# A change to a kernel

A Trainium2 kernel in raw Bass. Each change is traced through the code before it is run; then its result is given, and at the end why.

## The inputs

From the reference program:

~~~python
D_MODEL = 1024
BATCH = 1
SEQ = 256
DEPTH = 2
DEC_BATCH = 8
DEC_SEQ = 4
PAST_LEN = 1024
PAGE_SIZE = 128
HEAD_DIM = 64
ROT_DIM = HEAD_DIM // 4
ROPE_THETA = 500000.0
NORM_EPS = 1e-6
SCALE = HEAD_DIM ** -0.5
NEG_INF = -1e30
TINY = 1e-30
FORCE = 1e9
DIL_PATTERNS = ((128, 1), (512, 4), (2048, 16))
N_DIL = len(DIL_PATTERNS)
A_HEADS = 8
A_KV = 2
A_REP = A_HEADS // A_KV
A_WIDTH = A_HEADS * HEAD_DIM
A_QBLOCK = 128
B_WIDTH = D_MODEL // 2
CONV_W = 3
C_HEADS = 8
C_KV = 2
C_REP = C_HEADS // C_KV
C_WIDTH = C_HEADS * HEAD_DIM
CMP_LEN = 32
CMP_STRIDE = 16
CMP_HIDDEN = 2 * HEAD_DIM
SLC_BLOCK = 64
SLC_TOP = 16
WIN_C = 512
BAND = 128
C_QBLOCK = 64
N_NSA_ROWS = 4
N_BRANCH = 3
IN_NAMES = tuple(n for n, _ in IN_SPLITS)
IN_OFFSETS = tuple(int(v) for v in np.cumsum([w for _, w in IN_SPLITS])[:-1])
N_IN = sum(w for _, w in IN_SPLITS)
kernel_name = 'hybrid_dilated_conv_nsa_decoder_step'
~~~

The reference program's inputs, by name, type and shape:

~~~text
x_prompt: float32 [1, 256, 1024]
x_sample: float32 [8, 4, 1024]
cache_dil1_kv: float32 [2, 8, 128, 2, 2, 64]
cache_dil4_kv: float32 [2, 8, 512, 2, 2, 64]
cache_dil16_kv: float32 [2, 8, 1024, 2, 2, 64]
cache_win_kv: float32 [2, 8, 512, 2, 2, 64]
state_conv: float32 [2, 8, 2, 512]
cache_nsa_kv: float32 [2, 80, 128, 4, 2, 64]
page_table: int32 [8, 8]
norm_g: float32 [2, 1024]
w_in: float32 [2, 1024, 9752]
conv_w: float32 [2, 3, 512]
cmp_pe_k: float32 [2, 32, 64]
cmp_pe_v: float32 [2, 32, 64]
cmp_wk1: float32 [2, 2048, 128]
cmp_wk2: float32 [2, 128, 64]
cmp_wv1: float32 [2, 2048, 128]
cmp_wv2: float32 [2, 128, 64]
w_up_a: float32 [2, 512, 1024]
w_up_b: float32 [2, 512, 1024]
w_up_c: float32 [2, 512, 1024]
w_out: float32 [2, 1024, 1024]
final_norm_g: float32 [1024]
~~~

## The kernel

This version passes the check below. Parts that the changes do not touch are left out, as marked.

~~~python
import concourse.bass as bass
from concourse import mybir
import collections
import numpy as np
FP32 = mybir.dt.float32
BF16 = mybir.dt.bfloat16
I32 = mybir.dt.int32
R32 = mybir.dt.float32r
ALU = mybir.AluOpType
ACT = mybir.ActivationFunctionType
AX = mybir.AxisListType
P = 128
D_MODEL = 1024
KT = D_MODEL // P
DEPTH = 2
SEQ = 256
REQ = 8
NEW = 4
NS = REQ * NEW
T = SEQ + NS
# ... lines 21 to 27 left out
HD = 64
HALF_ROT = 8
THETA = 500000.0
KV = 2
REP = 4
# ... lines 33 to 37 left out
WT = WIDTH // P
CMP_LEN, CMP_STRIDE, SLC = 32, 16, 64
NCP = (SEQ - CMP_LEN) // CMP_STRIDE + 1
NROW = (SEQ // 2 + 16) // 8
POS_ROW = SEQ // 2 // 8
# ... lines 43 to 48 left out
RB = REQ // HB
# ... lines 50 to 52 left out
KEYED = ("d1", "d4", "d16", "win", "slc")
NK = len(KEYED)
VW = NK * P
VCOL = {n: P * i for i, n in enumerate(KEYED)}
A_TYPES = ("d1", "d4", "d16")
FILLS_BANK = (("A", 0, REP - 1), ("A", 1, REP - 1), ("C", 1, REP - 1))
TILES = [("k", t) for t in KEYED] + [("cmp", 0), ("cmp", 1)] + [("q", t, r) for t in range(4) for r in range(REP)] + \
# ... lines 60 to 68 stand in the diff
S_SNEW = S_WNEW + NS
S_SLC = S_SNEW + NS
S_CMP = S_SLC + PAST
S_ALL = S_CMP + 64
MASK_COLS = dict(a=3 * 256, c=256, cmp0=256, cmp1=256, sd4=D4, smix0=MIX, smix1=MIX, swin=WIN,
                 smisc0=P, smisc1=P)
def mask_at():
    at, out = 0, {}
# ... lines 77 to 81 left out
    layer = 0
def of_layer(key, layer):
    return (Now.layer if layer is None else layer, key)
class Signal:
    def __init__(self, nc, name, keys, by=1):
        self.sem, self.by, self.name = nc.alloc_semaphore(name), by, name
# ... lines 88 to 90 left out
    def inc(self, key, layer=None):
        self.raised += 1
        assert self.place[of_layer(key, layer)] == self.raised, (self.name, key)
        return self.sem, self.by
    def at(self, key, layer=None):
        return self.sem, self.by * self.place[of_layer(key, layer)]
class Ring:
    def __init__(self, nc, name, keys, n, by=1, parts=lambda key: 1, free=True, first=0, given=(), restart=False,
# ... lines 99 to 101 left out
        self.full = [nc.alloc_semaphore(f"{name}{b}_full") for b in range(n)]
        self.free = [nc.alloc_semaphore(f"{name}{b}_free") for b in range(n)] if free else None
        self.released = set()
        self.slot, self.nth, self.fills, self.last = {}, {}, {}, {}
# ... lines 106 to 114 left out
    def buf(self, key, layer=None):
        return self.slot[of_layer(key, layer)]
    def fill(self, key, layer=None):
        return self.full[self.buf(key, layer)], self.by
    def is_full(self, key, layer=None):
        return self.full[self.buf(key, layer)], self.by * self.fills[of_layer(key, layer)]
# ... lines 121 to 127 left out
    def is_used(self, key, layer=None):
# ... lines 129 to 134 left out
def prompt_units():
    return [(br, qt, r) for br in "AC" for qt in range(2) for r in range(REP)]
FEATS = [("za", kt) for kt in range(WT)] + [("zc", kt) for kt in range(WT)] + \
        [(kind, kt) for kt in range(WT) for kind in ("h", "c", "b", "zb")]
def unit_types(u):
    br, qt, _ = u
    if br == "C":
        return [("slc", "win")]
    return [A_TYPES] if qt == 0 else [A_TYPES[0:2], A_TYPES[2:3]]
def unit_chunks(u):
    return [(t, kb) for types in unit_types(u) for t in types for kb in range(u[1] + 1)]
# ... lines 146 to 151 left out
def steps(layer):
    out = []
    def splits(item, *quarters):
        return [(kind, item, q) for q in quarters for kind in ("round", "split")]
    def of_tile(kind, n):
        return (kind, ("tok", n // 4) if n < len(TILES) else ("feat", 0), n % 4)
    def tile_splits(*places):
# ... lines 159 to 184 stand in the diff
    units, feats, late = prompt_units(), list(FEATS), []
    def next_feat():
        n = len(FEATS) - len(feats)
        step = [("feat",) + feats.pop(0)]
        return step + (splits(("feat", (n + 2) // 4), (n + 2) % 4) if n + 2 < len(FEATS) else []) + \
# ... lines 190 to 194 left out
    for i, u in enumerate(units):
        out.append(("score", u, 0))
        if i == 0:
            out.append(("gct",))
        if len(unit_types(u)) == 2:
            out += next_feat() + tail(i - 2) + [("score", u, 1)] + late
        else:
            out += (tail(i - 2) if u[0] == "C" else []) + [("exp", u)] + next_feat() + \
                (tail(i - 2) if u[0] == "A" else []) + late + [("scale", u)]
        late = []
        if i >= 2:
            out.append(("pv", units[i - 2]))
            if units[i - 2][0] == "A" and units[i - 2][2] == REP - 1:
# ... lines 208 to 248 left out
    for j, (fh, i) in enumerate(items):
        if j == 0:
            continue
# ... lines 252 to 261 left out
            if ahead < 6:
                out += splits(("up",) + items[ahead], q2)
    return [(layer, s) for s in out]
def start(layer, i):
    return [(layer, ("start", i))] + [(layer, ("square", i))] * (layer > 0)
# ... lines 267 to 274 stand in the diff
            out += [(layer, ("down", i // 4, i % 4))] + start(layer + 1, i)[::-1 if layer + 1 == DEPTH else 1]
            if 2 <= i < 6:
                out += [(layer, (kind, ("down", 1), i - 2)) for kind in ("round", "split")]
            elif i == 6 and layer + 1 < DEPTH:
                out += halves(layer + 1, 0) + halves(layer + 1, 1)
            elif i == 7 and layer + 1 < DEPTH:
                out.append((layer + 1, ("round", ("tok", 0), 2)))
    return out + [(DEPTH, ("root",)), (DEPTH, ("spread",))] + [(DEPTH, ("y", i)) for i in range(KT // 2)]
def trunk_program(nc, a, o):
    ALL = program_steps()
    STEPS = [s for layer, s in ALL if layer == 0]
# ... lines 286 to 289 left out
    of = lambda *kinds: [s for s in STEPS if s[0] in kinds]
# ... lines 291 to 293 left out
    def sb(name, shape, dt=FP32):
        place[name] = row_end[0]
        n = int(np.prod(shape[1:])) * (2 if dt == BF16 else 4)
        row_end[0] += -(-n // 32) * 32
        return nc.alloc_sbuf_tensor_at(name, shape, dt, offset=SBUF_BASE + place[name])
    def rounded(name, shape, tail="_r"):
# ... lines 300 to 338 left out
    w_gc = sb("w_gc", [P, KT, 32])
    gct = sb("gct", [P, 3, 24])
    oT = [sb(f"oT_{m}", [P, WT, T]) for m in "abc"]
    raw_q = [oT[0], oT[2], oT[1], oT[0]]
    raw_v = oT[2]
    qTA = long[:, 0:3 * REP * SEQ].rearrange("p (t r n) -> p t r n", t=3, r=REP)
    w1 = long[:, :].rearrange("p (k l n) -> p k l n", k=2, l=16)
    mT = long[:, 0:KT * T].rearrange("p (k n) -> p k n", k=KT)
    qTC = sb("qTC", [P, REP, SEQ])
    kT = sb("kT", [P, NK, SEQ])
    ktf = kT[:, :, :].rearrange("p t n -> p (t n)")
    kcr, kct = ktf[:, 0:256], ktf[:, 256:512]
    kTn = sb("kTn", [P, NK, NS])
# ... lines 352 to 359 left out
    PT = sb("PT", [P, 2, 768])
    swapped = PT[:, :, :].rearrange("p s n -> p (s n)")[:, 0:REP * T].rearrange("p (r n) -> p r n", r=REP)
# ... lines 362 to 386 left out
    ustart = sb("ustart", [P, WT, REQ, 2])
    conv_w = sb("conv_w", [P, WT, 3])
    tanh = sb("tanh", [P, 4, T])
    prod = sb("prod", [P, T])
    raw_k = [oT[1][:, 0:4, :], prod[:, :].unsqueeze(1)]
    w2 = sb("w2", [P, 2, HD])
    pe_c = sb("pe_c", [P, 2, 16])
# ... lines 394 to 397 left out
    def col(at, n=1):
# ... lines 399 to 417 left out
    for layer, s in ALL:
# ... lines 419 to 454 left out
    BIG = Ring(nc, "big", layered(big_keys), 3, by=16, free=False, first=2, given=[(0, ("tok", 0))], restart=True)
# ... lines 456 to 466 left out
    plain = big
# ... lines 468 to 494 left out
    def high_used_by(layer, k):
        for keys in (gate_keys, up_keys, split_keys):
            if k in keys and keys.index(k) >= 2:
                return layer, keys[keys.index(k) - 2]
# ... lines 499 to 501 left out
    page_keys = [("cmp", which, hb) for hb in range(HB) for which in range(2)] + \
        [("slc", 0, 1), ("slc", 0, 0), ("slc", 1, 0), ("slc", 1, 1)]
    PAGE_PLACES = [paged[0], paged[1], big[0], long]
    PAGE_SLOTS = {("cmp", 0, 0): 1, ("cmp", 1, 0): 0, ("cmp", 0, 1): 1, ("cmp", 1, 1): 0, ("slc", 0, 1): 2,
                  ("slc", 0, 0): 1, ("slc", 1, 0): 0, ("slc", 1, 1): 3}
# ... lines 507 to 509 left out
    PG = [Ring(nc, f"pages_{who}", layered(page_keys), 4, by=16, parts=lambda key, z=z: len(page_share(key, z)),
               free=False, slots=PAGE_SLOTS.get)
          for z, who in enumerate(("pool", "sp"))]
    def pgb(key):
        return PAGE_PLACES[PAGE_SLOTS[key]][:, :].rearrange("p (b g n) -> p b g n", b=RB, g=PAGES)
    sig = lambda name, keys, by=1: Signal(nc, name, layered(keys), by)
    layer_in = sig("layer_in", ["all"], 16 * 5)
    w1_in = sig("w1_in", ["all"], 16)
    x_rounded = Signal(nc, "x_rounded", all_of("start"))
    x_split = Signal(nc, "x_split", [z for z in all_of("start") if z[0] < DEPTH])
    squared = Signal(nc, "squared", all_of("square"))
# ... lines 521 to 527 stand in the diff
    o_split = sig("outputs_split", list(range(3)))
    ROPED = [s[1:] for s in of("rope")]
    roped = sig("roped", ROPED)
    paired = sig("raw_rows_paired", ["all"])
    tanh_done = sig("tanh_done", [s for s in of("feat") if s[1][0] == "z"])
    u_state = sig("conv_state_ready", ["all"])
    maxed = sig("max_ready", UNITS)
    expd = sig("probs_ready", UNITS)
    weighed = sig("weights_ready", [u for u in UNITS if u[0] == "C"])
    a_scaled = sig("mixer_a_probs_scaled", [u for u in UNITS if u[0] == "A"])
    c_scaled = sig("mixer_c_probs_scaled", [u for u in UNITS if u[0] == "C"])
    cmp_scaled = sig("cmp_probs_scaled", [0, 1])
    HIDDEN = [s for s in of("ghidt", "hid") if s[0] == "ghidt" or s[3:] == (0, 1)]
    hid_tanh = sig("hidden_tanh", HIDDEN)
    hid_done = sig("hidden_ready", HIDDEN)
    zeroed = sig("blocks_zeroed", ["all"])
    kc_done = sig("kc_roped", ["p", 0, 1])
    cexpd = sig("cmp_probs_ready", [0, 1])
    smaxed = sig("row_max_ready", [s[1:] for s in of("sexp")])
    sexpd = sig("row_probs_ready", [s[1:] for s in of("sexp")])
    cnormed = sig("cmp_probs_normed", [0, 1])
    so_done = sig("rows_out_ready", of("soA", "soC"))
    b_ready = sig("mixer_b_ready", list(range(WT)))
    o_rounded = sig("outputs_rounded", list(range(3)))
# ... lines 552 to 556 left out
    x_in = [nc.alloc_semaphore(f"x{i}_in") for i in range(KT // 2)]
    first_in = [nc.alloc_semaphore(f"first_weights{q}_in") for q in range(4)]
# ... lines 559 to 566 left out
        before = tanhs[i - 4]
# ... lines 568 to 577 left out
        before = PTR.before(key)
        return pt_used(*before) if before else (None, 0)
    def big_used(layer, key):
        kind = key[0]
# ... lines 582 to 593 left out
        kind, which, hb = key
# ... lines 595 to 618 left out
    def load_pages(queue, key, z, numbers, requests=range(RB)):
        kind, which, hb = key
        if key in page_keys[0:2]:
            queue.wait_ge(*big_used(Now.layer, split_keys[page_keys.index(key) - 2]))
        elif key == ("slc", 0, 1):
            queue.wait_ge(*big_used(Now.layer, ("kA", 1)))
        elif key == ("slc", 1, 1):
# ... lines 626 to 628 left out
        for i in page_share(key, z):
            b, g = divmod(i, PAGES)
            if b in requests:
                src = a["pool"][Now.layer, bass.ds(numbers[hb][i], 1), :, which + 2 * (kind == "slc"), :]
                queue.dma_start(pgb(key)[:, b, g, :], src.rearrange("a p n -> (a p) n")).then_inc(*PG[z].fill(key))
    with nc.Block() as block:
        @block.sync
        def _(sp):
            Now.layer = 0
            def load_x(i):
                sp.dma_start(x[:, 2 * i:2 * i + 2, :], a["x"][:, 2 * i:2 * i + 2, :]).then_inc(x_in[i], 16)
            def load_first(q):
                sp.dma_start(split_part(bigb(("tok", 0)), ("tok", 0), q), split_part(a["w_tok"][0, 0], ("tok", 0), q))\
                    .then_inc(first_in[q], 16)
# ... lines 643 to 649 stand in the diff
                load_first(q)
            for dst, src in CONSTS:
                sp.dma_start(dst, src).then_inc(const_in, 16)
            for layer in LAYERS:
                Now.layer = layer
                n_copies = 0
                copies = [(n, b) for n in ("dil1", "dil4", "dil16", "win") for b in range(REQ)]
                def copy_cache(name, b):
                    old, new = a["cache_" + name], o["kept_" + name]
                    n = old.shape[2]
                    src = old[layer, b, NEW:n, :].rearrange("n c -> (n c)").rearrange("(s e) -> s e", s=16)
                    dst = new[layer, b, 0:n - NEW, :].rearrange("n c -> (n c)").rearrange("(s e) -> s e", s=16)
                    sp.dma_start(dst, src).then_inc(copied, 16)
                for key in loads:
                    if (layer, key) == (0, ("feat", 0)):
                        numbers = page_numbers(sp, 1)
                    if key == ("vA", 0):
                        load_pages(sp, ("cmp", 0, 0), 1, numbers)
                    elif key == ("kA", 1):
                        load_pages(sp, ("cmp", 1, 0), 1, numbers)
                    elif key == ("vA", 1):
                        load_pages(sp, ("cmp", 0, 1), 1, numbers)
                    elif key == ("win", 1):
                        load_pages(sp, ("cmp", 1, 1), 1, numbers)
                    elif key == ("gate", 0, 0):
                        load_pages(sp, ("slc", 0, 1), 1, numbers)
                        load_pages(sp, ("slc", 0, 0), 1, numbers)
                        load_pages(sp, ("slc", 1, 1), 1, numbers, (0, 1))
                        sp.wait_ge(*pages_used(layer, ("slc", 0, 0)))
                    elif key == ("up", 0, 0):
                        load_pages(sp, ("slc", 1, 0), 1, numbers)
                        load_pages(sp, ("slc", 1, 1), 1, numbers, (2, 3))
                    elif key == ("gate", 0, 2):
# ... lines 683 to 695 stand in the diff
                    elif kind == "feat":
                        dst, src = buf[:, :], a["w_feat"][layer, key[1]]
                    elif kind == "kA":
                        dst, src = buf[:, 0:RB * 896], a["k_a"][layer, key[1]]
                    elif kind == "vA":
                        dst, src = buf[:, 0:RB * 896], a["v_a"][layer, key[1]]
                    elif kind == "win":
                        dst, src = buf[:, :], a["kv_win"][layer, key[1]]
                    elif kind == "gate":
                        dst, src = buf[:, :], a["w_gate"][layer, key[1], key[2]]
                    elif kind == "up":
                        dst, src = buf, a["w_up"][layer, key[1], key[2]]
# ... lines 708 to 713 stand in the diff
                    if n_copies < len(copies) and key not in (("tok", 0), ("tok", 1)):
                        for _ in range(3 if kind == "feat" else 2):
                            if n_copies < len(copies):
                                copy_cache(*copies[n_copies])
                                n_copies += 1
                assert n_copies == len(copies)
            for i in range(KT // 2):
                sp.wait_ge(y_ready, i + 1)
                sp.dma_start(o["y"][:, 2 * i:2 * i + 2, :], xnT[:, 2 * i:2 * i + 2, :]).then_inc(y_out, 16)
            sp.wait_ge(copied, 16 * DEPTH * len(copies))
# ... lines 724 to 730 stand in the diff
            def store(dst, src, done=stored_new):
                pool.dma_start(dst, src).then_inc(done, 16)
                return 1
            n_stores, n_new = 0, 0
# ... lines 735 to 742 stand in the diff
                    pool.wait_ge(*PJ.is_used(("proj", TILES.index(("cmp", 1)))))
                    n_stores += store(o["raw_rows"][layer], raw_cmp, stored)
                elif s == ("vturn", 0):
                    for j in (3, 0):
                        pool.wait_ge(*TR.is_used(("vturn", j)))
                    n_stores += store(o["values_prompt"][layer], v_prompt, stored)
                    n_new += store(o["values_new"][layer], v_new)
                elif k == "scale" and s[1][0] == "C":
                    u = s[1]
                    slot = UNITS.index(u) % 2
# ... lines 753 to 775 left out
        def _(pe):
            mm = nc.tensor.matmul
            def precise(out, lhs, rhs, n, weights, quarter, ready=None):
                pe.wait_ge(*split_done.at(("split", weights, quarter)))
# ... lines 780 to 795 left out
            for layer, s in ALL:
                Now.layer = layer
                k = s[0]
                if k == "root":
                    pe.wait_ge(set_up, 4)
                    wait(pe, TR.is_free(s))
                    if layer < DEPTH:
                        pe.wait_ge(*summed.at(("square", KT - 1)))
                        mm(tr(s)[:, 0:T], ones[:, :], total[:, 0:T], start=True, stop=True).then_inc(*TR.fill(s))
                        continue
                    pe.wait_ge(*summed.at(("square", KT - 2)))
                    for n, part in enumerate((total, squared_x[(KT - 1) % 2])):
                        if n:
                            pe.wait_ge(*squared.at(("square", KT - 1)))
# ... lines 810 to 813 left out
                elif k == "rnt":
                    pe.wait_ge(*inverted.at(("root",)))
# ... lines 816 to 818 left out
                elif k == "spread":
                    pe.wait_ge(*inverted.at(("root",)))
# ... lines 821 to 832 left out
                elif k == "gc":
                    wait(pe, PJ.is_free(s))
                    pe.wait_ge(*layer_in.at("all"))
# ... lines 836 to 862 left out
                elif k == "feat":
                    i = FEATS.index(s[1:])
# ... lines 865 to 867 left out
                    wh, wl = parts_of(item, q4)
                    precise(pj(s)[:, 0:T], lambda c: (wh[:, c, :], wl[:, c, :]),
                            lambda c: (xnT_high[:, c, :], xnT_low[:, c, :]), KT, item, q4).then_inc(*PJ.fill(s))
                elif k == "score":
                    _, u, j = s
# ... lines 873 to 879 stand in the diff
                        for g in range(KV):
                            rows = slice(HD * g, HD * (g + 1))
                            q = qTA[rows, A_TYPES.index(t), r, P * qt:P * (qt + 1)] if br == "A" else \
                                qTC[rows, r, P * qt:P * (qt + 1)]
                            last = mm(sc(s + (g,))[:, i * nk:(i + 1) * nk], q, kT[rows, KEYED.index(t), 0:nk],
# ... lines 885 to 887 left out
                elif k == "pturn":
                    u = s[1]
                    slot = UNITS.index(u) % 2
                    pe.wait_ge(*(a_scaled if u[0] == "A" else c_scaled).at(u))
# ... lines 892 to 895 left out
                elif k == "pv":
                    u = s[1]
                    br, qt, r = u
                    okey = ("o", br, qt)
# ... lines 900 to 945 left out
                elif k == "cscore":
                    qt = s[1]
                    wait(pe, SC.is_free(s))
                    pe.wait_ge(*kc_done.at("p"))
# ... lines 950 to 1003 left out
                elif k == "sscore":
                    _, hb, what = s
                    wait(pe, SC.is_free(s))
                    if what in ("d4", "mix"):
                        pe.wait_ge(*BIG.is_full(("kA", hb)))
                        keys = bigb(("kA", hb))[:, 0:RB * 896].rearrange("p (b n) -> p b n", b=RB)
                    elif what == "win":
                        pe.wait_ge(*BIG.is_full(("win", hb)))
# ... lines 1012 to 1019 left out
                    def add(out, qs, ks):
# ... lines 1021 to 1040 left out
                    elif what == "cmp":
                        pe.wait_ge(*kc_done.at(hb))
# ... lines 1043 to 1047 left out
                    else:
                        z = int(what[-1])
                        for pg in PG:
                            pe.wait_ge(*pg.is_full(("slc", 0, hb)))
# ... lines 1052 to 1070 left out
                elif k == "sturn":
                    _, hb, what = s
                    branch, parts = SROWS[what]
                    for br in branch:
                        pe.wait_ge(*sexpd.at((hb, br)))
# ... lines 1076 to 1080 left out
                elif k == "spv":
# ... lines 1082 to 1087 left out
                    if what in ("d4", "mix"):
                        pe.wait_ge(*BIG.is_full(("vA", hb)))
# ... lines 1090 to 1116 left out
                    else:
                        z = int(what[-1])
                        for pg in PG:
                            pe.wait_ge(*pg.is_full(("slc", 1, hb)))
# ... lines 1121 to 1154 left out
        def _(act):
# ... lines 1156 to 1158 left out
            for layer, s in ALL:
                Now.layer = layer
                k = s[0]
                if k == "start":
# ... lines 1163 to 1165 left out
                    if layer == 0:
                        if i == 0:
                            act.wait_ge(g_in, 16)
                        act.wait_ge(x_in[i // 2], 16)
# ... lines 1170 to 1173 left out
                elif k == "square":
# ... lines 1175 to 1177 left out
                    if i >= 2:
                        act.wait_ge(*summed.at(("square", max(i - 2, 1))))
                    f(squared_x[i % 2][:, 0:T], x[:, i, :], ACT.Square).then_inc(*squared.inc(s))
                elif k == "root":
                    act.wait_ge(*TR.is_full(s))
                    dst, src = (rnB, tr(s)[:, 0:T]) if layer < DEPTH else (rn, tr(s)[:, 0:3])
                    f(dst, src, ACT.Sqrt, bias=eps, scale=1.0 / D_MODEL).then_inc(*TR.release(s))
                elif k == "rnt":
# ... lines 1186 to 1193 stand in the diff
                    act.wait_ge(*PJ.is_full(s))
                    kind = TILES[i][0]
                    if TILES[i] in RAW_AFTER:
                        act.wait_ge(*roped.at(RAW_AFTER[TILES[i]]))
                    dst = raw_q[TILES[i][1]][:, TILES[i][2], :] if kind == "q" else raw_k[i // K_SLC][:, i % K_SLC, :] \
                        if kind == "k" else prod[:, :] if i == V_SLC else raw_v[:, i - V_FIRST, :]
                    f(dst, pj(s)[:, 0:T], ACT.Copy, scale=SCALE if kind == "q" else 1.0).then_inc(*PJ.release(s))
                elif k == "vturn":
                    act.wait_ge(*TR.is_full(s))
                    j = s[1]
                    if j == 0:
                        slc = slice(VCOL["slc"], VCOL["slc"] + P)
                        for tt, n in enumerate(PARTS):
                            last = f(v_prompt[:, tt, slc] if tt < 2 else v_new[:, slc], tr(s)[0:n, P * tt:P * (tt + 1)],
# ... lines 1208 to 1212 left out
                elif k == "round":
                    item, q = s[1:]
                    if (layer, item) == (0, ("tok", 0)):
                        act.wait_ge(first_in[q], 16)
# ... lines 1217 to 1254 left out
                elif k == "exp":
                    u = s[1]
                    slot = UNITS.index(u) % 2
                    br, qt, r = u
# ... lines 1259 to 1269 left out
                elif k == "pturn":
                    u = s[1]
                    if u != UNITS[0]:
                        act.wait_ge(*unit_used(UNITS[UNITS.index(u) - 1]))
# ... lines 1274 to 1344 left out
        def _(dve):
# ... lines 1346 to 1356 left out
            def split(high, low, full):
# ... lines 1358 to 1360 left out
            def turn_pairs(part, turned):
                n = part.shape[1]
                cos, sin = (rot_n[:, z, :].unsqueeze(1).to_broadcast([P, n, T]) for z in range(2))
                link(v.stream_shuffle(turned, part, SWAP))
                v.tensor_tensor(turned, turned, sin, ALU.mult)
                link(v.tensor_tensor(part, part, cos, ALU.mult))
                return part, turned
# ... lines 1368 to 1372 left out
            for layer, s in ALL:
# ... lines 1374 to 1381 left out
                elif k == "square":
# ... lines 1383 to 1391 left out
                    else:
                        dve.wait_ge(*summed.at(("square", i - 1)))
                        v.tensor_tensor(total[:, 0:T], total[:, 0:T], squared_x[i % 2][:, 0:T], ALU.add)\
                            .then_inc(*summed.inc(s))
                elif k == "root":
                    dve.wait_ge(*TR.is_used(s))
                    if layer < DEPTH:
                        v.reciprocal(rnB, rnB).then_inc(*inverted.inc(s))
                        dve.wait_ge(*inverted.at(s))
                        continue
# ... lines 1402 to 1406 left out
                elif k == "rots":
# ... lines 1408 to 1411 left out
                elif k == "proj" and TILES[s[1]][0] == "cmp":
                    dve.wait_ge(*PJ.is_full(s))
                    v.tensor_tensor(raw_cmp[:, TILES[s[1]][1], :], pj(s)[:, 0:T], rnB, ALU.mult).then_inc(*PJ.release(s))
                elif k == "norm":
                    i = s[1]
                    v.scalar_tensor_tensor(xnT[:, i, :], x[:, i, :], gT[:, layer, i:i + 1], rnB, ALU.mult, ALU.mult)\
# ... lines 1418 to 1424 stand in the diff
                    two = slice(2 * s[1], 2 * s[1] + 2)
                    dve.wait_ge(*TR.is_full(("spread",)))
                    v.tensor_tensor(xnT[:, two, :], xg[:, two, :],
                                    tr(("spread",))[:, 0:T].unsqueeze(1).to_broadcast([P, 2, T]), ALU.mult)\
                        .then_inc(y_ready, 1)
                elif k == "split":
                    item, q = s[1:]
                    h_part, l_part, full = high_part(item, q), *(split_part(z, item, q) for z in (low(item), bigb(item)))
                    dve.wait_ge(*high_done.at(("round", item, q)))
                    v.tensor_tensor(l_part, full, h_part.bitcast(FP32), ALU.subtract).then_inc(*split_done.inc(s))
                elif k == "gct":
                    dve.wait_ge(*TR.is_used(s))
                    link(v.tensor_scalar(gct[:, 0:2, :], gct[:, 0:2, :], 1.0, 0.5, ALU.add, ALU.mult))
                elif k == "osplit":
                    i = s[1]
                    dve.wait_ge(*o_rounded.at(i))
# ... lines 1441 to 1467 stand in the diff
                        dve.wait_ge(*PJ.is_used(("proj", TILES.index(("cmp", kind)))))
                    dve.wait_ge(*layer_in.at("all"))
                    for kv in range(KV):
                        last = v.tensor_copy(cT[:, :, kv, P:P + 16], pe_c[:, :, :])
                        for par in range(2):
                            pairs = raw_cmp[HD * kv:HD * (kv + 1), :, 0:SEQ].rearrange("p k (n z) -> p k n z", z=2)
                            last = v.tensor_copy(cT[HD * par:HD * (par + 1), :, kv, 0:P], pairs[:, :, :, par])
                    last.then_inc(*paired.inc("all"))
                elif k == "feat":
                    kind, kt = s[1:]
                    if kind == "h":
                        if kt == 0:
                            dve.wait_ge(*layer_in.at("all"))
                            v.memset(uext[:, 0:2], 0.0)
                        v.tensor_copy(uext[:, SEQ + 2:].rearrange("p (b t) -> p b t", t=6)[:, :, 0:2],
                                      ustart[:, kt, :, :])
                        continue
                    dve.wait_ge(*PJ.is_full(s))
                    un = uext[:, SEQ + 2:].rearrange("p (b t) -> p b t", t=6)
                    if kind == "c":
                        dve.wait_ge(*PJ.is_used(("feat", "h", kt)))
                        v.tensor_tensor(uext[:, 2:SEQ + 2], pj(s)[:, 0:SEQ], hsb[:, 0:SEQ], ALU.mult)
                        v.tensor_tensor(un[:, :, 2:6], pj(s)[:, SEQ:T].rearrange("p (b t) -> p b t", t=NEW),
                                        hsb[:, SEQ:T].rearrange("p (b t) -> p b t", t=NEW), ALU.mult)\
# ... lines 1492 to 1508 left out
                    elif kind == "zb":
# ... lines 1510 to 1512 left out
                        v.scalar_tensor_tensor(part, tn, 1.0, pj(s)[:, 0:T], ALU.add, ALU.mult).then_inc(*PJ.release(s))
# ... lines 1514 to 1516 left out
                    else:
                        dve.wait_ge(*tanh_done.at(s))
                        tn = tanh[:, tanh_slot[s], :]
                        v.scalar_tensor_tensor(oT[0 if kind == "za" else 2][:, kt, :], tn, 1.0, pj(s)[:, 0:T],
                                               ALU.add, ALU.mult).then_inc(*PJ.release(s))
                elif k == "score":
                    _, u, j = s
                    br, qt, r = u
# ... lines 1525 to 1532 left out
                    types = unit_types(u)[j]
# ... lines 1534 to 1560 left out
                elif k == "scale":
                    u = s[1]
                    br, qt, r = u
# ... lines 1564 to 1586 left out
                elif k == "ghidt":
# ... lines 1588 to 1597 left out
                    v.scalar_tensor_tensor(g_hid, g_hidt, 1.0, g_hidp, ALU.add, ALU.mult).then_inc(*hid_done.inc(s))
                elif k == "hid" and s[3:] == (1, 1):
                    key = s[0:4]
                    dve.wait_ge(*PJ.is_full(key))
                    dve.wait_ge(*hid_done.at(HIDDEN[HIDDEN.index(s[0:3] + (0, 1)) - 1]))
# ... lines 1603 to 1606 left out
                elif k == "hid" and s[3:] == (0, 1):
# ... lines 1608 to 1613 left out
                    for g in range(KV):
                        last = v.scalar_tensor_tensor(
# ... lines 1616 to 1618 left out
                            ALU.add, ALU.add)
                    last.then_inc(*PJ.release(key))
                    dve.wait_ge(*hid_tanh.at(s))
                    if hb:
                        dve.wait_ge(*PJ.is_full(("vc" if kind else "kc", 0)))
                    v.scalar_tensor_tensor(hid[kind], hidt, 1.0, hidp, ALU.add, ALU.mult)\
                        .then_inc(*hid_done.inc(s))
# ... lines 1626 to 1632 stand in the diff
                    cos, sin = (z[:, 0:min(n, 64)].unsqueeze(1).to_broadcast([P, max(n // 64, 1), min(n, 64)])
                                for z in (blk_c, blk_s))
                    link(v.stream_shuffle(turned, part, SWAP))
                    v.tensor_tensor(by_block(turned), by_block(turned), sin, ALU.mult)
                    link(v.tensor_tensor(by_block(part), by_block(part), cos, ALU.mult))
                    if k == "gkc":
                        for g in range(KV):
                            rows = slice(HD * g, HD * (g + 1))
                            last = v.tensor_tensor(kcz[rows, g, 0:NCP], part[rows, :], turned[rows, :], ALU.add)
                    else:
                        last = v.tensor_tensor(kcT[s[1]], by_block(part), by_block(turned), ALU.add)
                    last.then_inc(*kc_done.inc(who))
                elif k == "gates":
# ... lines 1646 to 1653 left out
                    link(v.tensor_scalar(sg_all, sg_all, 1.0, 0.5, ALU.add, ALU.mult))
# ... lines 1655 to 1672 left out
                elif k == "sexp":
# ... lines 1674 to 1676 left out
                    if what == "slc":
                        dve.wait_ge(*SC.is_used(("sscore", hb, "new")))
# ... lines 1679 to 1709 left out
                elif k in ("soA", "soC"):
# ... lines 1711 to 1729 left out
                    for j, (c, coef) in enumerate(terms):
                        src = ob(okey)[:, c:c + HD]
# ... lines 1732 to 1743 left out
                elif k in ("sgateA", "sgateC"):
# ... lines 1745 to 1747 left out
                    for par in range(2):
                        rows = slice(HD * par, HD * (par + 1))
                        src = tr(s)[rows, 0:P].rearrange("p (b z c t) -> p z c b t", b=RB, z=2, t=NEW)[:, par, :, :, :]
# ... lines 1751 to 1754 left out
                elif k == "up":
# ... lines 1756 to 1761 left out
                    dst = mT[:, ft, :] if i == 0 else prod[:, :]
# ... lines 1763 to 1772 left out
                elif k == "down":
# ... lines 1774 to 1776 left out
                    v.scalar_tensor_tensor(part, pj(s)[:, 0:T], 0.25, part, ALU.mult, ALU.add).then_inc(*PJ.release(s))
# ... lines 1778 to 1801 left out
    key = rb * 1000 + rg * 100 + rt
# ... lines 1803 to 1833 left out
    at, total = mask_at()
# ... lines 1835 to 1847 left out
def layouts(x_prompt, x_sample, cache_dil1_kv, cache_dil4_kv, cache_dil16_kv, cache_win_kv, state_conv, cache_nsa_kv,
            page_table, norm_g, w_in, conv_w, cmp_pe_k, cmp_pe_v, cmp_wk1, cmp_wk2, cmp_wv1, cmp_wv2, w_up_a, w_up_b,
            w_up_c, w_out, final_norm_g):
    A = {}
# ... lines 1852 to 1854 left out
    at, cols = 0, {}
# ... lines 1856 to 1873 left out
    A["w_gc"] = tiles(np.pad(cols["g_c"], ((0, 0), (0, 0), (0, 8))), 32)[:, 0].reshape(D, P, KT, 32)
# ... lines 1875 to 1916 left out
def kernel(**inputs):
# ... lines 1918 to 1940 left out
    for n, t, w in (("dil1", "d1", D1), ("dil4", "d4", D4), ("dil16", "d16", D16), ("win", "win", WIN)):
        z = rows(keys[:, KEYED.index(t)], values[:, KEYED.index(t)])
        outs.append(np.ascontiguousarray(z[:, SEQ - min(w, SEQ):SEQ])[:, None])
        new = z[:, SEQ:].reshape(DEPTH, REQ, NEW, 2, KV, HD)
# ... lines 1945 to 1951 left out
~~~

## The check

Each version is built for the chip and then run in the instruction-level simulator with its race detector on. The run must end, and the outputs must be finite and agree with the reference within bounds. A version can fail by a data race, a semaphore race, a deadlock, NaN or inf, wrong values, a read of memory that it has not written, or a refusal by the build. The simulator fills memory that was never written with NaN and refuses most reads of bytes that still belong to an earlier tile. The race detector takes semaphore waits and drains, with what follows from them, as order. Queue order serves between TensorE's matmuls and transposes, except in the row-tile case below; on another engine it does not order a compute instruction's write after an earlier compute instruction's read, whatever the distance. It also counts as data races, when nothing orders them, two engines on one PSUM bank and 32-partition quadrant, reads included; two matmuls from different row tiles of one tiling mode into one bank and quadrant; and two Pool instructions in which different Q7 cores both read or both write the same 16 partitions, the cores being counted from each operand's start partition. A wait on an engine's compute instruction covers its earlier compute instructions. Most reads of SBUF or PSUM bytes last written under another tensor's name are refused, padding included.

## Change 1, to the kernel above

~~~diff
--- before.py
+++ after.py
@@ -60,9 +60,9 @@
         [("v", t) for t in KEYED]
 V_SLC = TILES.index(("v", "slc"))
 V_FIRST, K_SLC = TILES.index(("v", "d1")), TILES.index(("k", "slc"))
-RAW_AFTER = {("q", 2, 0): ("k", 0), ("q", 3, 0): ("q", 0), ("v", "d1"): ("q", 1), ("v", "slc"): ("k", 1)}
-ROPES = {TILES.index(("k", "win")): ("k", 0), K_SLC: ("k", 1)} | \
-        {TILES.index(("q", t, REP - 1)): ("q", t) for t in range(4)}
+RAW_AFTER = {("q", 2, 0): ("k", 0, 1), ("q", 3, 0): ("q", 0, 1), ("v", "d1"): ("q", 1, 1), ("v", "slc"): ("k", 1, 0)}
+ROPE_AT = {4: ("k", 0, 0), 5: ("k", 1, 0), 7: ("k", 0, 1)} | {9 + 4 * t + 2 * h: ("q", t, h) for t in range(4) for h in range(2)}
+NORM_AT = {10 + 2 * i: i for i in range(KT)}
 MIX = P + K16 + 3 * NS
 S_MIX, S_WIN = D4, D4 + MIX
 S_WNEW = S_WIN + WIN
@@ -159,26 +159,25 @@
         return [of_tile(kind, n) for n in places for kind in ("round", "split")]
     for i in range(len(TILES)):
         out.append(("proj", i))
-        if i < 12:
-            if i + 3 < 14:
-                out.append(of_tile("round", i + 3))
-            out.append(of_tile("split", i + 2))
-        if layer == 0 and i < 2:
-            out += [("square", 4 * i + z) for z in range(4)]
-        root = 0 if layer else 2
-        if i == root:
-            out += [("root",), ("rots",)]
-        elif i == root + 2:
-            out.append(("rnt",))
-        out += [("nlow", z) for z in range(KT) if z == i - 20] + [("norm", z) for z in range(KT) if z == i - 19]
-        if i < 12:
-            pass
-        elif i < 14:
-            out += tile_splits(2 * i - 10, 2 * i - 9)
+        if i == 0:
+            out += [of_tile("split", 2), of_tile("round", 3)]
+            if layer == 0:
+                out += [("square", 3), of_tile("split", 3)] + [("square", z) for z in range(4, KT)]
+            else:
+                out += [of_tile("split", 3), ("root",), ("rots",)]
+        elif i < 4:
+            out += tile_splits(*({1: (4,), 2: (5, 6), 3: (7,)}, {1: (4, 5), 2: (6,), 3: (7,)})[layer][i])
         elif i + 4 < len(TILES) + 2:
             out += tile_splits(i + 4)
-        if i in ROPES:
-            out.append(("rope",) + ROPES[i])
+        if (layer, i) == (0, 3):
+            out += [("root",), ("rots",)]
+        if i == (2 if layer else 5):
+            out.append(("rnt",))
+        for kind, z in (("nround", i - 1), ("nlow", i - 2), ("norm", i)):
+            if z in NORM_AT:
+                out.append((kind, NORM_AT[z]))
+        if i in ROPE_AT:
+            out.append(("rope",) + ROPE_AT[i])
         if i == TILES.index(("cmp", 1)):
             out.append(("pairs",))
     out += [("vturn", 1), ("vturn", 2), ("gc",), ("vturn", 3), ("vturn", 0)]
@@ -267,8 +266,8 @@
 def program_steps():
     halves = lambda layer, q: [(layer, (kind, ("tok", 0), q)) for kind in ("round", "split")]
     starts = [start(0, i) for i in range(KT)]
-    out = sum(starts[0:4], []) + halves(0, 0) + sum(starts[4:], []) + halves(0, 1)
-    out.append((0, ("round", ("tok", 0), 2)))
+    out = sum(starts[0:4], []) + halves(0, 0) + sum(starts[4:], []) + [(0, ("square", 0))] + halves(0, 1)
+    out += [(0, ("square", 1)), (0, ("square", 2)), (0, ("round", ("tok", 0), 2))]
     for layer in range(DEPTH):
         out += steps(layer)
         for i in range(KT):
@@ -521,7 +520,7 @@
     summed = Signal(nc, "squares_summed", [z for z in all_of("square") if z != (DEPTH, ("square", KT - 1))])
     inverted = Signal(nc, "norm_factor_ready", all_of("root"))
     normed = sig("normed", of("norm"))
-    norm_rounded = sig("norm_rounded", of("norm"))
+    norm_rounded = sig("norm_rounded", of("nround"))
     xn_split = sig("xn_split", range(KT))
     high_done = Signal(nc, "weights_rounded", all_of("round"))
     split_done = Signal(nc, "weights_split", all_of("split"))
@@ -643,7 +642,7 @@
             load_x(0)
             load_x(1)
             load_first(0)
-            sp.wait_ge(x_in[1], 16)
+            sp.wait_ge(x_in[0], 16)
             load_x(2)
             load_x(3)
             for q in range(1, 4):
@@ -683,13 +682,12 @@
                         sp.wait_ge(*pages_used(layer, ("slc", 0, 1)))
                     for user in place_used_by(layer, key):
                         sp.wait_ge(*big_used(*user))
-                    if key == ("tok", 0):
-                        for dst, src in ((w_gc[:, :, :], a["w_gc"][layer]), (conv_w[:, :, :], a["conv_w"][layer]),
-                                         (ustart[:, :, :, :], a["conv_state"][layer]), (w2[:, :, :], a["w2"][layer]),
-                                         (pe_c[:, :, :], a["cmp_pe"][layer])):
-                            sp.dma_start(dst, src).then_inc(layer_in.sem, 16)
-                        if layer == 0:
-                            continue
+                    if (layer, key) == (0, ("tok", 0)):
+                        continue
+                    if key == ("tok", 1 if layer == 0 else 0):
+                        layer_loads = [(w_gc[:, :, :], a["w_gc"][layer]), (conv_w[:, :, :], a["conv_w"][layer]),
+                                       (ustart[:, :, :, :], a["conv_state"][layer]), (w2[:, :, :], a["w2"][layer]),
+                                       (pe_c[:, :, :], a["cmp_pe"][layer])]
                     buf, kind = bigb(key), key[0]
                     if kind == "tok":
                         dst, src = buf[:, :], a["w_tok"][layer, key[1]]
@@ -708,6 +706,9 @@
                     else:
                         dst, src = buf[:, :], a["w_out"][layer, key[1]]
                     sp.dma_start(dst, src).then_inc(*ring_of(key).fill(key))
+                    if kind == "tok":
+                        while layer_loads:
+                            sp.dma_start(*layer_loads.pop(0)).then_inc(layer_in.sem, 16)
                     if key == ("feat", 5):
                         sp.wait_ge(*SC.is_full(("score", ("A", 1, REP - 1), 1, KV - 1)))
                         sp.dma_start(long[:, :], a["w1"][layer]).then_inc(*w1_in.inc("all"))
@@ -724,7 +725,7 @@
             sp.wait_ge(y_out, 16 * (KT // 2))
         @block.gpsimd
         def _(pool):
-            pool.wait_ge(first_in[3], 16)
+            pool.wait_ge(*BIG.is_full(("tok", 1)))
             for dst, src in LATE:
                 pool.dma_start(dst, src).then_inc(late_in, 16)
             numbers = page_numbers(pool, 0)
@@ -735,8 +736,8 @@
             for layer, s in ALL:
                 Now.layer = layer
                 k = s[0]
-                if s == ("rope", "k", 1):
-                    pool.wait_ge(*roped.at(("k", 1)))
+                if s == ("rope", "k", 0, 1):
+                    pool.wait_ge(*roped.at(("k", 0, 1)))
                     n_stores += store(o["keys_prompt"][layer], kT[:, :, :], stored)
                     n_new += store(o["keys_new"][layer], kTn[:, :, :])
                 elif k == "pairs":
@@ -873,7 +874,7 @@
                     br, qt, r = u
                     nk = P * (qt + 1)
                     if r == 0 and j == 0:
-                        pe.wait_ge(*roped.at(("q", 2 if br == "A" else 3)))
+                        pe.wait_ge(*roped.at(("q", 2 if br == "A" else 3, 1)))
                     for g in range(KV):
                         wait(pe, SC.is_free(s + (g,)))
                     for i, t in enumerate(unit_types(u)[j]):
@@ -1186,8 +1187,8 @@
                     act.wait_ge(*TR.is_full(s))
                     f(rn[:, 0:2], tr(s)[:, 0:2], ACT.Copy)
                     f(rn[0:NS, 2:3], tr(s)[0:NS, 2:3], ACT.Copy).then_inc(*TR.release(s))
-                elif k == "norm":
-                    act.wait_ge(*normed.at(s))
+                elif k == "nround":
+                    act.wait_ge(*normed.at(("norm", s[1])))
                     f(xnT_high[:, s[1], :], xnT[:, s[1], :], ACT.Copy).then_inc(*norm_rounded.inc(s))
                 elif k == "proj" and TILES[s[1]][0] != "cmp":
                     i = s[1]
@@ -1418,7 +1419,7 @@
                         .then_inc(*normed.inc(s))
                 elif k == "nlow":
                     i = s[1]
-                    dve.wait_ge(*norm_rounded.at(("norm", i)))
+                    dve.wait_ge(*norm_rounded.at(("nround", i)))
                     v.tensor_tensor(xnT_low[:, i, :], xnT[:, i, :], xnT_high[:, i, :].bitcast(FP32), ALU.subtract)\
                         .then_inc(*xn_split.inc(i))
                 elif k == "y":
@@ -1441,27 +1442,28 @@
                     v.tensor_tensor(oT_low[i][:, :, :], oT[i][:, :, :], oT_high[i].bitcast(FP32), ALU.subtract)\
                         .then_inc(*o_split.inc(i))
                 elif k == "rope":
-                    kind, t = s[1:]
-                    i = next(j for j in ROPES if ROPES[j] == (kind, t))
-                    for j in {max(i - 1, 0), i}:
+                    kind, t, half = s[1:]
+                    part = slice(2 * half, 2 * half + (1 if (kind, t) == ("k", 1) else 2))
+                    i = {"k": 4 * t, "q": TILES.index(("q", t, 0)) if kind == "q" else 0}[kind] + part.stop - 1
+                    for j in (i - 1, i):
                         dve.wait_ge(*PJ.is_used(("proj", j)))
                     if s[1:] != ROPED[0]:
                         dve.wait_ge(*roped.at(ROPED[ROPED.index(s[1:]) - 1]))
-                    source = raw_q[t][:, :, :] if kind == "q" else raw_k[t]
-                    part, turned = turn_pairs(source, swapped[:, 0:source.shape[1], :])
+                    source = raw_q[t][:, part, :] if kind == "q" else raw_k[t][:, part, :]
+                    plain, turned = turn_pairs(source, swapped[:, 0:source.shape[1], :])
                     if kind == "k":
-                        types = slice(4 * t, min(4 * t + 4, NK))
-                        v.tensor_tensor(kT[:, types, :], part[:, :, 0:SEQ], turned[:, :, 0:SEQ], ALU.add)
-                        last = v.tensor_tensor(kTn[:, types, :], part[:, :, SEQ:T], turned[:, :, SEQ:T], ALU.add)
+                        types = slice(4 * t + part.start, 4 * t + part.stop)
+                        v.tensor_tensor(kT[:, types, :], plain[:, :, 0:SEQ], turned[:, :, 0:SEQ], ALU.add)
+                        last = v.tensor_tensor(kTn[:, types, :], plain[:, :, SEQ:T], turned[:, :, SEQ:T], ALU.add)
                     else:
-                        dst = qTA[:, t, :, :] if t < 3 else qTC[:, :, :]
-                        v.tensor_tensor(dst, part[:, :, 0:SEQ], turned[:, :, 0:SEQ], ALU.add)
+                        dst = qTA[:, t, part, :] if t < 3 else qTC[:, part, :]
+                        v.tensor_tensor(dst, plain[:, :, 0:SEQ], turned[:, :, 0:SEQ], ALU.add)
                         for kv in range(KV):
                             rows = slice(HD * kv, HD * (kv + 1))
                             new, new_turned = (z[rows, :, SEQ:T].rearrange("p r (b t) -> p b r t", b=REQ)
-                                               for z in (part, turned))
+                                               for z in (plain, turned))
                             out = qblk[rows, t, :, :].rearrange("p h (b k r t) -> p (h b) k r t", b=RB, k=KV, r=REP)
-                            last = v.tensor_tensor(out[:, :, kv, :, :], new, new_turned, ALU.add)
+                            last = v.tensor_tensor(out[:, :, kv, part, :], new, new_turned, ALU.add)
                     last.then_inc(*roped.inc(s[1:]))
                 elif k == "pairs":
                     for kind in range(2):
@@ -1626,7 +1628,7 @@
                 elif k in ("gkc", "kc"):
                     who = "p" if k == "gkc" else s[1]
                     dve.wait_ge(*PJ.is_used(s))
-                    dve.wait_ge(*(roped.at(("q", 3)) if who == "p" else kc_done.at("p" if who == 0 else 0)))
+                    dve.wait_ge(*(roped.at(("q", 3, 1)) if who == "p" else kc_done.at("p" if who == 0 else 0)))
                     n = NCP if k == "gkc" else 256
                     part, turned = kcr[:, 0:n], kct[:, 0:n]
                     by_block = lambda z: z.rearrange("p (b n) -> p b n", n=min(n, 64))
~~~

### Trace

1. The diff, hunk by hunk:
 - Tables: RAW_AFTER keys gain a half. ROPES becomes ROPE_AT, and NORM_AT is new.
 - steps(): new places for round/split, squares 3 to 7, root, rots, rnt, norm/nround/nlow and half ropes.
 - program_steps(): squares 0, 1 and 2 move ahead of layer 0.
 - norm_rounded is keyed by "nround".
 - SP waits x_in[0] instead of x_in[1].
 - The five layer_in loads go after the tok load.
 - Pool's first wait changes from first_in[3] to `BIG.is_full(("tok", 1))`.
 - Pool's key store hangs on rope ("k", 0, 1).
 - PE waits roped ("q", 2 or 3, 1).
 - ACT's norm branch becomes nround, and nlow waits on it.
 - The DVE rope body works on a slice of types or heads.
 - gkc waits roped ("q", 3, 1).

2. Tile order: 5 k (0 to 4), 2 cmp (5, 6), 16 q (7 to 22), 5 v (23 to 27), 28 in all. Are all rounds and splits still made, once each and in order? Layer 0 enters with rounds 0 to 2 and splits 0 and 1. Step 0 gives split 2, round 3, split 3. Steps 1 to 3 give 4, then 5 and 6, then 7. Step 4 gives 8, step 12 gives 16, and step 25 gives 29. Layer 1 gives 4 and 5, then 6, then 7. Before, the last was also 29 (feat 0, quarter 1). The sequence is whole.

3. Does an earlier round reach a high buffer still in use? Tile 8 opens tok 2 at step 4, two items after tok 0, whose last matmuls are proj 3. Tile 12 comes at step 8, after proj 7. Each such wait points to PE work earlier in program order, so no cycle arises here.

4. Squares: ACT square 2 waits `summed` at max(0, 1) = 1. DVE meets square 1 before square 2. Square 4 waits summed 2, and DVE's order is square 2, split 2, square 3, split 3, square 4. Split 3 waits round 3, which ACT issues before square 3. The chain closes. Root follows step 3 in layer 0, after square 7. Rots precedes the first rope, at step 4.

5. Rope indices: `i` is 1 for (k,0,0), 4 for (k,1,0), and 3 for (k,0,1). For q it is 7+4t+1 or 7+4t+3. The places are 4, 5, 7 and 9+4t+2h, always after the awaited proj. For (k,1), part is 0:1 and prod unsqueezed has one row. For q half 1, part is 2:4, `qTA[:, t, 2:4, :]` matches a two-row source, and `out[:, :, kv, part, :]` has shape rows, 8, 2, 4, as `new` has. Can the shared `swapped` be overwritten while a previous rope reads it? `dve.wait_ge(*roped.at(ROPED[...-1]))` closes that.

6. Raw buffers: q 2 overwrites oT[1] from tile 15 after rope (k,0,1) at step 7. q 3 overwrites oT[0] from tile 19 after (q,0,1) at step 11. v overwrites oT[2] from tile 23 after (q,1,1) at step 15. v slc overwrites prod after (k,1,0). All are awaited. The pool store of all of kT waits (k,0,1), which is the last k rope in the order k00, k10, k01.

7. Norms: z is normed at 10+2z (10 to 24), rounded at 11+2z (to 25) and subtracted at 12+2z (to 26), all below 28. nlow 0 at step 12 waits ACT's step 11, and ACT waits step 10. Signal keys `("nround", z)` match `inc(s)`. The normed parts already overlapped the tok projections from step 19, so the earlier writes meet no tok operand. Placement lines for xnT are left out.

8. SP loads: in layer 0, tok 0 is skipped and tok 1 defines layer_loads, with five loads of 16 = 80, matching by = 16 * 5. In layer 1, tok 0 defines it, and later tok items find the list empty. The copies are skipped for tok 0 and tok 1 as before. x_in[0] is its own semaphore with one DMA of 16. This holds.

9. Pool's new first line is `pool.wait_ge(*BIG.is_full(("tok", 1)))`. Which layer does it name? `is_full(self, key, layer=None)` uses `of_layer(key, layer)`, which takes `Now.layer` when layer is None. The old line used a bare semaphore and did not depend on it.

10. What is Now.layer at that line? The sync body sets `Now.layer = 0`, then `for layer in LAYERS: Now.layer = layer`, which leaves 1 with DEPTH = 2. After the loop SP has only the y, copied and y_out waits. Next come `@block.gpsimd`, `def _(pool):` and the new wait. Pool sets Now.layer only in its later `for layer, s in ALL`. The bodies are traced in the order written, so the key is (1, ("tok", 1)).

11. Its value: fills for the layer 1 item are counted after the layer 0 fills of the same BIG slot, at 16 each. Could `restart=True` make the two values equal? The constructor lines are left out. No printed line clears these semaphores, and `free=False` with `first=2` speaks of slot choice. Waits of layer 1 on a never-cleared semaphore need a cumulative count, or they would be met by layer 0's fill. So pool waits for more than the first 16, up to the load of layer 1's tok 1.

12. Can that load be issued while pool stands still? Behind the wait are the LATE loads, `page_numbers(pool, 0)`, pool's share of the pages and all pool stores. PE in layer 0 has `for pg in PG: pe.wait_ge(*pg.is_full(("slc", 0, hb)))`, where PG[0] is pool's share. SP at ("gate", 0, 0) of layer 0 waits `pages_used(layer, ("slc", 0, 0))`, which needs that PE work. SP issues its loads in queue order, so layer 1's tok 1 is never reached. Pool waits for SP, SP for PE, PE for pool: a closed cycle on every schedule.

13. Would another fault come first? The waits in steps 2 to 8 close, and `plain` as a local in the DVE body hides the outer name only there; other printed DVE lines do not use it. The stale layer in pool's first wait is certain on every schedule, subject only to the unprinted meaning of `restart`. The forecast is that all engines stop in layer 0.

Verdict before the run: it deadlocks (chance of passing: 7 in 100).

### Result

The version deadlocked.

~~~text
DeadlockException: Deadlock detected!
simulate(): machine quiescent with 10 timeline(s) still parked — deadlock:
  Core 0: PL waits for SP, SP waits for PL.
  Core 0: PL is stuck at I-2177 (DMACopy, kernel.py:730): big0_full (Sem119) is 32 and must be >= 112. SP I-533 (DMACopy, kernel.py:708) would add 16, but comes 123 instructions after I-164, where SP is stuck; 9 more instructions would add to it.
  Core 0: SP is stuck at I-164 (TensorLoad, kernel.py:615): late_constants_in (Sem184) is 0 and must be >= 224. PL I-2177 (DMACopy, kernel.py:730) would add 16, but PL is stuck at it; 13 more instructions would add to it.
  Core 0: ACT is stuck at I-11975 (EventSemaphore, just before kernel.py:1233): big0_full (Sem119) is 32 and must be >= 48. SP I-533 (DMACopy, kernel.py:708) would add 16, but comes 123 instructions after I-164, where SP is stuck; 9 more instructions would add to it.
  Core 0: PE is stuck at I-4656 (EventSemaphore, just before kernel.py:786): proj_bank1_free (Sem103) is 12 and must be >= 13. ACT I-11978 (Activation, kernel.py:1201) would add 1, but comes 2 instructions after I-11975, where ACT is stuck; 116 more instructions would add to it.
~~~

## Trying a fix

Steps 9 to 11 found it: PL's `big0_full` at 112 is layer 1's fill of `("tok", 1)`, seven fills of 16. SP stops earlier than step 12 said, in `page_numbers`, on `late_constants_in`, 0 of 224. The wait must name layer 0.

~~~diff
--- before.py
+++ after.py
@@ -726,5 +726,5 @@
         @block.gpsimd
         def _(pool):
-            pool.wait_ge(*BIG.is_full(("tok", 1)))
+            pool.wait_ge(*BIG.is_full(("tok", 1), 0))
             for dst, src in LATE:
                 pool.dma_start(dst, src).then_inc(late_in, 16)
~~~

`of_layer` keeps an explicit 0, so Pool waits for layer 0's load of `("tok", 1)`, which SP issues before it needs `late_constants_in`. Pool then issues the LATE loads, and SP's wait for 224 can end. ACT's wait for 48 and PE's wait behind it follow. The later fills of `big0_full` are likely ordered through the use of tok 1. The main risk is a fault that the early stop hid: the earlier norm writes or half ropes meeting a buffer placed on a left-out line. Chance of passing: 74 in 100.

The patched version passed the check.

The patch passed in the simulator, was not run on a chip, and cures the fault: Pool now waits for layer 0's load of `("tok", 1)`. It gives up no part of the change, and no other printed place shows the same slip. "SP stops earlier than step 12 said, in `page_numbers`" guesses at a left-out body; the message gives only a TensorLoad at kernel.py:615 and the semaphore `late_constants_in`. That the later fills of `big0_full` come after the use of tok 1 rests on `place_used_by` and `big_used`, whose lines are left out in whole or in part. The pass does not prove each hunk separately.

## Why change 1 failed

The deciding rule comes from the code: a key without a layer takes the `Now.layer` last set at build time, and a wait keeps the count that it was built with. The engine bodies are traced one after another, and the Pool body sets `Now.layer` only in its later step loop.

The kernel before the change waited there on the bare semaphore `first_in[3]`, which depends on no layer.

A chip would hang too (not run): the hangs page of the Trainium skill names unsatisfiable semaphore waits as a cause.

The trace in hindsight. The forecast was right. Steps 9 and 10 decided it: the default layer, and its value 1 when Pool's first wait is built.

Step 12 closes the cycle by the wrong path. "Pool waits for SP, SP for PE, PE for pool" is false: the message gives "PL waits for SP, SP waits for PL". SP does not get as far as ("gate", 0, 0). The step listed the LATE loads but did not follow who waits for them.

Step 11 rested on left-out `Ring` lines. Its remark that `free=False` speaks of slot choice is false: the printed line `self.free = ... if free else None` shows that it only leaves out the free semaphores. Nothing later rests on that remark. The required count, well above the one reached, settles that layer 1's count was not met by layer 0's early fills. The pass of the patched version supports the closings of steps 2 to 8 for the simulator only. Step 1 says that the keys of `RAW_AFTER` gain a half; its keys are unchanged, and it is the rope names in its values that gain one. Nothing later rests on this.

To carry over. When a wait on a bare semaphore is replaced by a lookup that defaults to a build-time global such as `Now.layer`, check the global's value where that line is traced, especially at the head of an engine body, and follow what stands behind the wait.
